# A change to a kernel

A Trainium2 kernel in raw Bass. Each change is traced through the code before it is run; then its result is given, and at the end why.

## The inputs

From the reference program:

~~~python
D_MODEL = 1024
BATCH = 1
SEQ = 1024
DEPTH = 1
CHUNK = 64
N_LEFT_CHUNKS = 8
LEFT = N_LEFT_CHUNKS * CHUNK
BAND = (N_LEFT_CHUNKS + 1) * CHUNK
ATTN_HEADS = 8
HEAD_DIM = 64
D_ATTN = ATTN_HEADS * HEAD_DIM
MAX_REL = 256
N_REL = 2 * MAX_REL + 1
D_CONV = D_MODEL - D_ATTN
CONV_WIDTH = 31
N_BRANCHES = 2
D_IN = 2 * D_CONV + 3 * D_ATTN + N_BRANCHES * D_MODEL
N_EXPERTS = 16
N_GROUPS = 4
EXPERTS_PER_GROUP = N_EXPERTS // N_GROUPS
TOP_K = 2
D_FF_EXPERT = 512
ALPHA = (2.0 * DEPTH) ** 0.25
BETA = (8.0 * DEPTH) ** -0.25
LN_EPS = 1e-5
kernel_name = "hybrid_conv_chunkattn_grouped_moe_deepnorm"
_drawn_inputs = setup_inputs
def setup_inputs(seed: int = 0) -> dict:
    key = jax.random.key(seed)
    ks = jax.random.split(key, 24)
    L, D = DEPTH, D_MODEL
    nrm = lambda k, shape, s: jax.random.normal(k, shape, jnp.float32) * s
    return {
        "x": nrm(ks[0], (BATCH, SEQ, D), 1.0),
        "w_in": nrm(ks[1], (L, D, D_IN), D ** -0.5),
        "b_in": nrm(ks[2], (L, D_IN), 0.02),
        "w_dw": nrm(ks[3], (L, CONV_WIDTH, D_CONV), CONV_WIDTH ** -0.5),
        "b_dw": nrm(ks[4], (L, D_CONV), 0.02),
        "ln_conv_g": 1.0 + nrm(ks[5], (L, D_CONV), 0.02),
        "ln_conv_b": nrm(ks[6], (L, D_CONV), 0.02),
        "w_conv_out": nrm(ks[7], (L, D_CONV, D), D_CONV ** -0.5),
        "rel_bias": nrm(ks[8], (L, ATTN_HEADS, N_REL), 0.1),
        "w_attn_out": nrm(ks[9], (L, D_ATTN, D), D_ATTN ** -0.5),
        "w_o": nrm(ks[10], (L, D, D), BETA * D ** -0.5),
        "b_o": nrm(ks[11], (L, D), 0.02),
        "ln1_g": 1.0 + nrm(ks[12], (L, D), 0.02),
        "ln1_b": nrm(ks[13], (L, D), 0.02),
        "w_router": nrm(ks[14], (D, N_EXPERTS), D ** -0.5),
        "b_router": nrm(ks[15], (N_EXPERTS,), 0.01),
        "w_gate_up": nrm(ks[16], (L, N_EXPERTS, D, 2 * D_FF_EXPERT), D ** -0.5),
        "w_down": nrm(ks[17], (L, N_EXPERTS, D_FF_EXPERT, D), BETA * D_FF_EXPERT ** -0.5),
        "ln2_g": 1.0 + nrm(ks[18], (L, D), 0.02),
        "ln2_b": nrm(ks[19], (L, D), 0.02),
    }
def setup_inputs(seed=0):
    import zlib
    import numpy as np
    out = dict(_drawn_inputs(seed))
    spreads = {}
    factors = {'b_in': 3.246,
     'b_dw': 3.32,
     'ln_conv_g': 4.58,
     'ln_conv_b': 8.0,
     'rel_bias': 5.346,
     'ln2_g': 8.47,
     'ln2_b': 8.262,
     'b_router': 3.111}
    for name, (base, spread) in spreads.items():
        noise = np.random.default_rng([zlib.crc32(name.encode()), seed]).standard_normal(out[name].shape)
        drawn = base * np.exp(spread * noise) if base else spread * noise
        out[name] = __import__('jax').numpy.asarray(drawn.astype(out[name].dtype))
    for name, factor in factors.items():
        out[name] = (out[name] * factor).astype(out[name].dtype)
    return out
~~~

## The kernel

This version passes the check below. Parts that the changes do not touch are left out, as marked.

~~~python
import numpy as np
import concourse.bass as bass
from concourse import mybir
from contextlib import ExitStack
F32 = mybir.dt.float32
F32R = mybir.dt.float32r
I32 = mybir.dt.int32
U32 = mybir.dt.uint32
ALU = mybir.AluOpType
ACT = mybir.ActivationFunctionType
AX = mybir.AxisListType
P = 128
D = 1024
SEQ = 1024
KC = D // P
TT = SEQ // P
HALF = 512
DC = 512
CB = DC // P
# ... lines 20 to 24 left out
BANDW = BANDT * P
SCALE = HD ** -0.5
NE, NGRP, EPG = 16, 4, 4
FF = 512
FC = FF // P
MAX_TILES = NE + (2 * SEQ - 1) // P
TAB = 32
WROWS = KC + FC
ALPHA = 2.0 ** 0.25
EPS = 1e-5
MASKED = -1e30
RING, RAWS = 4, 2
# ... lines 37 to 42 left out
def block_columns():
# ... lines 44 to 51 left out
        cols += [gc + j, ga + j, o + j]
    cols += [wo + j for j in range(KC)]
# ... lines 54 to 66 stand in the diff
    c[:, C_EARLIER:C_EARLIER + 16] = np.tril(np.ones((4, 4)), -1).ravel()
    return c
# ... lines 69 to 75 stand in the diff
        arena = ctx.enter_context(nc.sbuf_tensor("arena", [P, ARENA], mybir.dt.uint8))
        base = nc.sbuf_base - ARENA
        KB = 1024
        def at(name, shape, dt, kb):
            size = int(np.prod(shape[1:])) * 4
            assert kb * KB + size <= ARENA, name
            return nc.alloc_sbuf_tensor_at(name, shape, dt, offset=base + int(kb * KB))
# ... lines 83 to 96 left out
        bias = at("bias", [P, 2, BANDW], F32, 184.5)
# ... lines 98 to 100 left out
        tapped = at("tapped", [P, SEQ], F32, 116)
# ... lines 102 to 116 left out
        x1 = at("x1", [P, TT, D], F32, 170)
        bo_b = at("bo_b", [P, D], F32, 152.5)
        g1_b = at("g1_b", [P, D], F32, 156.5)
        b1_b = at("b1_b", [P, D], F32, 160.5)
        wh2 = at("wh2", [P, 4, KC, P], F32R, 120)
        wl2 = at("wl2", [P, 4, KC, P], F32R, 136)
        x1t = at("x1t", [P, KC, P], F32, 164.5)
        cst = at("cst", [P, C_REST], F32, 152.5)
# ... lines 125 to 131 stand in the diff
        gu_l = at("gu_l", [P, 2, KC, 1024], F32R, 64)
        gu_raw = at("gu_raw", [P, 2, KC, 1024], F32, 64)
        dn_h = at("dn_h", [P, FC, 1024], F32R, 128)
        dn_l = at("dn_l", [P, FC, 1024], F32R, 144)
        dn_raw = at("dn_raw", [P, FC, 1024], F32, 160)
        xg = at("xg", [P, D], F32, 176)
        xgh = at("xgh", [P, D], F32R, 180)
        xgl = at("xgl", [P, D], F32R, 184)
        hb = at("hb", [P, FF], F32, 188)
        hbh = at("hbh", [P, FF], F32R, 190)
# ... lines 142 to 152 stand in the diff
            t = at(name, shape, dt, small)
            small += -(-int(np.prod(shape[1:])) * 4 // 32) * 32 / KB
            return t
        b_in_t = tiny("b_in_t", [P, 36])
# ... lines 157 to 162 stand in the diff
        rinv = tiny("rinv", [P, 2])
        st6 = tiny("st6", [P, 2, 6])
        mv = tiny("mv", [P, TT, 2])
# ... lines 166 to 174 stand in the diff
        rows_i = tiny("rows_i", [P, NE], I32)
        br_b = tiny("br_b", [P, NE])
        ident_t = tiny("ident_t", [P, P])
        ident = ident_t[:]
        ps = ctx.enter_context(nc.psum_tensor("ps", [P, 8, HALF], F32))
        psf = ps[:, :, :].rearrange("p b n -> p (b n)")
        def sem(name):
            return ctx.enter_context(nc.semaphore(name))
        x_in = [sem(f"x_in{k}") for k in range(KC)]
        par_in = sem("par_in")
        raw_in = [sem(f"raw_in{r}") for r in range(RAWS)]
# ... lines 186 to 205 left out
        xres_in = [sem(f"xres_in{i}") for i in range(TT)]
        lnp_in = sem("lnp_in"); xres_ok = sem("xres_ok"); tap_p = sem("tap_p"); zero_ok = sem("zero_ok"); zero_out = sem("zero_out")
# ... lines 208 to 214 stand in the diff
            s, r = divmod(n - N_GLU, N_SEG)
            if 0 <= s < 2 and r < 2:
                eng.wait_ge(v_done, TT * (s + 1))
            elif n >= FIRST_WO:
                eng.wait_ge(wo_done, TT)
            else:
                eng.wait_ge(blk_used, blk(n))
# ... lines 222 to 231 left out
        with nc.Block() as block:
            @block.sync
            def _(sp):
# ... lines 235 to 248 left out
                sp.dma_start(ident, consts[:, C_ID:C_ID + P]).then_inc(par_in, 16)
# ... lines 250 to 253 left out
                after = {N_GLU + 6: 1, N_GLU + N_SEG + 4: 2, FIRST_OUT: 3}
                for n in range(RAWS, FIRST_WO + 4 + RAWS):
# ... lines 256 to 265 stand in the diff
                for t in range(TT):
                    if t == 3:
                        sp.wait_ge(m_lo, KC)
                    sp.dma_start(x1[:, t, :], x[P * t:P * t + P, :]).then_inc(xres_in[t], 16)
                for n in range(FIRST_WO + 4 + RAWS, N_BLOCKS):
                    load_block(n)
                sp.wait_ge(xres_ok, TT)
                sp.dma_start(cst[:], consts[:, C_TRI:C_WIDTH]).then_inc(wr_in, 16)
                sp.dma_start(wr_t[:], w_r).then_inc(wr_in, 16)
                sp.dma_start(br_b[:], b_r.partition_broadcast(P)).then_inc(wr_in, 16)
                sp.wait_ge(wo_done, TT)
                moe_parts["load_expert_0"](sp)
# ... lines 278 to 288 stand in the diff
                    hi, lo = (wh2[:, own], wl2[:, own]) if own >= 0 else (wh[:, n % RING], wl[:, n % RING])
                    pool.wait_ge(raw_in[n % RAWS], 16 * (n // RAWS + 1))
# ... lines 291 to 294 left out
                    pool.tensor_scalar(hi, raw[:, n % RAWS], 1.0, 1.0, ALU.mult, ALU.mult).then_inc(w_hi, 1)
                    pool.wait_ge(w_hi, n + 1)
                    pool.tensor_tensor(lo, raw[:, n % RAWS], hi, ALU.subtract).then_inc(w_lo, 1)
                def conv_taps(j, k0, k1):
                    pool.wait_ge(u_ready, j + 1)
                    for k in range(k0, k1):
                        tap, w = u[:, j, k:k + SEQ], dw_t[:, j, k:k + 1]
                        if k == 0:
                            pool.tensor_scalar(cv[:, j, :], tap, w, cpar[:, 0, j:j + 1], ALU.mult, ALU.add).then_inc(conv_p, 1)
                        else:
                            if k > 1:
                                pool.wait_ge(conv_p, k)
                            pool.tensor_scalar(tapped[:], tap, w, 1.0, ALU.mult, ALU.mult).then_inc(tap_p, 1)
                            pool.wait_ge(tap_p, k)
                            pool.wait_ge(conv_p, k)
                            pool.tensor_tensor(cv[:, j, :], cv[:, j, :], tapped[:], ALU.add).then_inc(conv_p, 1)
# ... lines 311 to 317 stand in the diff
                    split_block(N_GLU + 5 + 2 * i)
                for n in range(N_GLU + 10, FIRST_WO + 4):
# ... lines 320 to 324 left out
            def _(pe):
# ... lines 326 to 329 left out
                def weights_left(n, bank):
                    pe.wait_ge(w_lo, n + 1)
                    s = n % RING
                    for k in range(KC):
                        if n == 0:
                            pe.wait_ge(x_lo, k + 1)
                        for h in range(2):
                            c = slice(HALF * h, HALF * h + HALF)
                            last = mm3(ps[:, bank + h, :], wh[:, s, k], wl[:, s, k], xh[:, k, c], xl[:, k, c],
                                       k == 0, k == KC - 1)
                    return last
                for j in range(CB):
                    if j >= 2:
                        pe.wait_ge(u_ready, j - 1)
                    bank = 4 * (j % 2)
                    weights_left(2 * j, bank).then_inc(blk_used, 1)
                    weights_left(2 * j + 1, bank + 2).then_inc(blk_used, 1)
                def project_v(s):
# ... lines 348 to 350 left out
                    for t in range(TT):
# ... lines 352 to 359 left out
                        for k in range(KC):
                            last = mm3(ps[:, 4 + t % 4, 0:2 * P], xh[:, k, c], xl[:, k, c],
                                       wh[:, r:r + 2, k, :], wl[:, r:r + 2, k, :], k == 0, k == KC - 1)
                        last.then_inc(v_done, 1)
                def project_qk(b):
# ... lines 365 to 367 left out
                    for i in range(2):
                        pe.wait_ge(w_lo, n + i + 1)
                        r = (n + i) % RING
                        for h in range(2):
                            c = slice(HALF * h, HALF * h + HALF)
                            for k in range(KC):
                                last = mm3(ps[:, 2 * i + h, :], wh[:, r, k], wl[:, r, k], xh[:, k, c], xl[:, k, c],
                                           k == 0, k == KC - 1)
                            last.then_inc(blk_used if h else qk_half, 1)
                def scores(n, h):
# ... lines 378 to 383 left out
                    for k0 in range(0, nt * P, HALF):
                        w = min(HALF, nt * P - k0)
                        kk = slice(P * kt + k0, P * kt + k0 + w)
                        last = mm3(ps[:, 2 * h + k0 // HALF, 0:w], qh[r, q], ql[r, q], kh[r, kk], kl[r, kk], True, True)
# ... lines 388 to 498 left out
            def _(act):
# ... lines 500 to 586 left out
                for j in range(CB + 1):
                    if j < CB:
# ... lines 589 to 591 left out
                        act.activation(act_u[j % 2][:], cv[:, j, :], ACT.Silu, scale=cpar[:, 1, j:j + 1],
                                       bias=cpar[:, 2, j:j + 1]).then_inc(silu_done, 1)
# ... lines 594 to 609 left out
                for j in range(KC):
                    src = mixa if j < 4 else mixb
                    act.activation(mh[:, j, :], src[:, j % 4, :], ACT.Copy).then_inc(m_hi, 1)
                for t in range(TT + 1):
                    if t < TT:
                        act.wait_ge(st_ok, t + 1)
                        act.activation(rstd[:, t:t + 1], mv[:, t, 1:2], ACT.Sqrt, bias=eps[:]).then_inc(sd_ok, 1)
# ... lines 617 to 619 left out
            @block.vector
            def _(dve):
# ... lines 622 to 628 stand in the diff
                    a = 4 * (j % 2)
                    dve.scalar_tensor_tensor(out=u[:, j, PAD:], in0=psf[:, HALF * a:HALF * a + SEQ],
                                             scalar=b_in_t[:, j:j + 1], in1=sig[:, j % 2, :],
                                             op0=ALU.add, op1=ALU.mult).then_inc(u_ready, 1)
                def conv_taps(j, k0, k1):
                    dve.wait_ge(u_ready, j + 1)
                    for k in range(k0, k1):
                        tap, w = u[:, j, k:k + SEQ], dw_t[:, j, k:k + 1]
                        if k == 0:
                            dve.tensor_scalar(cv[:, j, :], tap, w, cpar[:, 0, j:j + 1], ALU.mult, ALU.add).then_inc(conv_d, 1)
# ... lines 639 to 671 left out
                def transposed_lo(n):
                    for j in range(chunks(n % TT)):
                        bank, cols, w = chunk(n, j)
# ... lines 675 to 777 left out
                for g in range(2):
                    for t in range(TT):
# ... lines 780 to 783 left out
                        dve.wait_ge(wo_done, i + 1)
                        if g == 0:
                            dve.wait_ge(xres_ok, t + 1)
                        dve.tensor_tensor(x1[:, t, c], x1[:, t, c], ps[:, i % 4, :], ALU.add).then_inc(wo_add, 1)
                        if g:
                            dve.wait_ge(wo_add, i + 1)
                            finish_row(t)
                moe_parts["vector"](dve)
# ... lines 792 to 824 stand in the diff
    by_te = lambda a: a.rearrange("p (t e) -> p t e", e=NE)
    by_g = lambda a: a.rearrange("p (g e) -> p g e", e=EPG)
    prob, t1, both, rk, pick0, pick1, pos, tot = (rt[:, i, :] for i in range(8))
    picks = (pick0, pick1)
    s8 = rt[:, 8, :].rearrange("p (i n) -> p i n", n=16)
    s32 = rt[:, 9, :].rearrange("p (i n) -> p i n", n=32)
    def load(eng, row, i):
        return eng.value_load(tab[0:1, row, bass.ds(i, 1)], min_val=0, max_val=NE - 1 if row == T_E else 1)
    def ends(eng):
        total = eng.value_load(cum_i[0:1, NE - 1:NE], min_val=NE, max_val=MAX_TILES)
        end2 = eng.value_load(ends_i[0:1, 0:1], min_val=NE - 2, max_val=MAX_TILES - 2)
        end1 = eng.value_load(ends_i[0:1, 1:2], min_val=NE - 1, max_val=MAX_TILES - 1)
        return total, end2, end1
    def when(eng, row, i, static, then):
        if static is not None:
            if static:
                then()
            return
        flag = load(eng, row, i)
        with eng.If(flag > 0):
            then()
        eng.nop()
    def split_gu(i):
        return True if isinstance(i, int) and i == 0 else None
    def split_dn(i):
        return {0: False, 1: True}.get(i) if isinstance(i, int) else None
    def load_gu(sp, e, par, rows_before=None):
        for j in range(4):
# ... lines 853 to 856 left out
            sp.dma_start(gu_raw[:, par, 2 * j:2 * j + 2, :], wexp[e][:, 2 * j:2 * j + 2, :]).then_inc(gu_in[j], 16)
    def load_dn(sp, e):
        sp.dma_start(dn_raw[:], wexp[e][:, KC:WROWS, :]).then_inc(dn_in, 16)
    def sync_part(sp):
        sp.wait_ge(wo_done, 2 * TT)
        load_gu(sp, 1, 1)
        sp.wait_ge(lg_done, TT)
        sp.wait_ge(x1_out, 16 * TT)
        load_dn(sp, 0)
        sp.wait_ge(ids_done, 2)
        sp.wait_ge(tables, 1)
        for e in range(1, NE):
# ... lines 869 to 894 stand in the diff
            pool.wait_ge(idc, i + 1)
            pool.sem_inc(id_set, 1)
# ... lines 897 to 909 stand in the diff
        step(1, False)
        step(2)
        with pool.Fori(3, MAX_TILES) as i:
# ... lines 913 to 929 stand in the diff
                pool.wait_ge(f_ln, t + 1)
                pool.tensor_tensor(xf[:, t, :], xf[:, t, :], g2_b[:], ALU.mult).then_inc(f_gp, 1)
                pool.wait_ge(f_gp, POOL_G.index(t) + 1)
            else:
                pool.wait_ge(f_g, t + 1 - sum(r < t for r in POOL_G))
            pool.tensor_tensor(xf[:, t, :], xf[:, t, :], b2_b[:], ALU.add).then_inc(f_ok, 1)
    def transpose_x1(pe, t):
        pe.wait_ge(x1_ok, t + 1)
        if t:
            pe.wait_ge(xt_rc, t)
        for k in range(KC):
            last = pe.transpose(psf[:, 4 * HALF + P * k:4 * HALF + P * k + P], x1[:, t, P * k:P * k + P], ident)
        last.then_inc(xt_r, 1)
    def logits(pe, t):
# ... lines 944 to 946 left out
        for k in range(KC):
            last = pe.matmul(ps[:, 6, NE * t:NE * t + NE], x1t[:, k, :], wr_t[:, k, :], start=k == 0, stop=k == KC - 1)
        last.then_inc(lg_done, 1)
# ... lines 950 to 953 left out
    def tensor_part(pe):
        pe.wait_ge(m_ready, 1)
        pe.matmul(ps[:, 3, 0:P], tri, both, start=True, stop=True)
        pe.matmul(ps[:, 4, 0:P], ones[:], both, start=True, stop=True).then_inc(pos_done, 1)
# ... lines 958 to 964 stand in the diff
        total, end2, end1 = ends(pe)
        def transpose_x(i):
            pe.wait_ge(gath, i * 16 + 16)
            if not (isinstance(i, int) and i == 0):
                pe.wait_ge(tx_lo, i)
            for k in range(KC):
                last = pe.transpose(psf[:, P * k:P * k + P], xg[:, P * k:P * k + P], ident)
            last.then_inc(tx_done, 1)
        def up(i):
# ... lines 974 to 980 stand in the diff
                               gu_h[:, bass.ds(par, 1), k, c], gu_l[:, bass.ds(par, 1), k, c], k == 0, k == KC - 1)
                if k % 2:
                    last.then_inc(gu_rows, 1)
        def transpose_h(i):
# ... lines 985 to 987 left out
            for k in range(FC):
                last = pe.transpose(ps[:, 4, P * k:P * k + P], hb[:, P * k:P * k + P], ident)
            last.then_inc(th_done, 1)
# ... lines 991 to 997 stand in the diff
                for h in range(2):
                    c = slice(HALF * h, HALF * h + HALF)
                    last = mm3(pe, ps[:, 6 + h, :], hbh[:, P * k:P * k + P], hbl[:, P * k:P * k + P],
                               dn_h[:, k, c], dn_l[:, k, c], k == 0, k == FC - 1)
            last.then_inc(dn_done, 1)
# ... lines 1003 to 1017 left out
            pe.nop()
# ... lines 1019 to 1035 stand in the diff
            act.wait_ge(lg_done, t)
        act.activation(x1t[:, :, :].rearrange("p k c -> p (k c)"), psf[:, 4 * HALF:6 * HALF], ACT.Copy).then_inc(xt_rc, 1)
    def scalar_part(act):
        act.wait_ge(r_exp_in, 1)
        act.activation(prob, prob, ACT.Exp).then_inc(r_exp, 1)
        def gu_high(e, par, rows):
            for k in rows:
                act.wait_ge(gu_in[k // 2], e * 16 + 16)
                act.activation(gu_h[:, par, k, :], gu_raw[:, par, k, :], ACT.Copy).then_inc(gu_hi, 1)
        act.wait_ge(wo_done, 2 * TT)
# ... lines 1046 to 1048 left out
        total, end2, end1 = ends(act)
# ... lines 1050 to 1054 left out
        def down_rows(i, first=False, before=None):
            e = 0 if first else load(act, T_E, i - 1)
            act.wait_ge(dn_in, e * 16 + 16)
            if not first:
                act.wait_ge(dn_done, i - 1 if before is None else before)
            for k in range(FC):
                act.activation(dn_h[:, k, :], dn_raw[:, k, :], ACT.Copy).then_inc(dn_hi, 1)
# ... lines 1062 to 1066 left out
        def gate_rows(i, rows):
            e, par = load(act, T_E, i), load(act, T_NEXT, i)
            gu_high(e + 1, bass.ds(par, 1), rows)
# ... lines 1070 to 1074 left out
        def step(i):
            first = isinstance(i, int) and i == 0
# ... lines 1077 to 1085 left out
        with act.Fori(3, MAX_TILES) as i:
            with act.If(i < total):
                step(i)
# ... lines 1089 to 1101 stand in the diff
    def vector_part(dve):
        count = [0]
        V = nc.vector
        def link(ins):
            count[0] += 1
            ins.then_inc(rchain, 1)
            dve.wait_ge(rchain, count[0])
        def over(a, n, m):
            return a.unsqueeze(2).broadcast_to([P, n, m])
# ... lines 1111 to 1125 left out
        top = s8[:, 0, 0:TT]
# ... lines 1127 to 1133 left out
        link(V.scalar_tensor_tensor(out=t1, in0=rk, scalar=1.5, in1=p, op0=ALU.is_lt, op1=ALU.mult))
        gs, gr = s32[:, 0, :], s32[:, 1, :]
        link(V.reduce_sum(gs, by_g(t1), AX.X))
        rank(gr, gs, 8, big[:, 0:128], big[:, 128:256])
        link(V.tensor_scalar(gr, gr, 0.5, None, ALU.is_lt))
        for c, pick in enumerate(picks):
# ... lines 1140 to 1145 stand in the diff
        n_e, nt, cum, base = (s8[:, i, :] for i in range(1, 5))
        link(V.reduce_sum(n_e, tot_et, AX.X))
        cmp7 = big[:, 0:NE * 7].rearrange("p (e k) -> p e k", k=7)
        link(V.tensor_tensor(cmp7, over(n_e, NE, 7), thr.unsqueeze(1).broadcast_to([P, NE, 7]), ALU.is_gt))
# ... lines 1150 to 1160 left out
        for c, pick in enumerate(picks):
            hi, lo, q = s8[:, 5, 0:TT], s8[:, 6, 0:TT], s8[:, 7, 0:TT]
            link(V.tensor_tensor(t1, pick, pos, ALU.mult))
            link(V.reduce_sum(lo, by_te(t1), AX.X))
            link(V.tensor_tensor(by_te(t1), by_te(pick), base.unsqueeze(1).broadcast_to([P, TT, NE]), ALU.mult))
            link(V.reduce_sum(hi, by_te(t1), AX.X))
            c8 = big[:, 0:TT * 7].rearrange("p (t k) -> p t k", k=7)
            link(V.tensor_tensor(c8, over(lo, TT, 7), thr.unsqueeze(1).broadcast_to([P, TT, 7]), ALU.is_ge))
# ... lines 1169 to 1178 stand in the diff
        et, fst, fl = s32[:, 0, :], s32[:, 1, :], s32[:, 2, :]
        ie = big[:, 0:TAB * NE].rearrange("p (i e) -> p i e", e=NE)
        link(V.tensor_tensor(ie, over(iota[:, 0:TAB], TAB, NE), cum.unsqueeze(1).broadcast_to([P, TAB, NE]), ALU.is_ge))
        link(V.reduce_sum(et, ie, AX.X))
# ... lines 1183 to 1189 left out
        link(V.tensor_copy(tab[:, T_SPLIT_DN, 1:TAB], fst[:, 0:TAB - 1]))
        link(V.scalar_tensor_tensor(out=tab[:, T_SPLIT_GU, :], in0=et, scalar=NE - 1.5, in1=fst, op0=ALU.is_lt, op1=ALU.mult))
        link(V.tensor_scalar(rows_i[:], cum, -1.0, 4.0, ALU.add, ALU.mult))
        link(V.tensor_scalar(ends_i[:, 0:1], cum[:, NE - 1:NE], -2.0, None, ALU.add))
# ... lines 1194 to 1206 stand in the diff
            dve.wait_ge(tx_hi, i + 1)
# ... lines 1208 to 1230 stand in the diff
            when(dve, T_SPLIT_DN, i, split_dn(i), lambda: down_rows(i, static and i == 1))
            if not (static and i < 2):
# ... lines 1233 to 1239 stand in the diff
        with dve.Fori(3, MAX_TILES) as i:
            with dve.If(i < total):
                step(i)
            dve.nop()
        when(dve, T_SPLIT_DN, total, None, lambda: down_rows(total))
# ... lines 1245 to 1257 stand in the diff
            dve.bn_aggr(mv[:, t, :], st6[:]).then_inc(f_mv, 1)
        def normalise(t):
            dve.wait_ge(f_sd, t + 1)
            dve.reciprocal(rstd[:, t:t + 1], rstd[:, t:t + 1]).then_inc(f_rs, 1)
            dve.wait_ge(f_rs, t + 1)
            dve.scalar_tensor_tensor(out=nmr[:, t:t + 1], in0=mv[:, t, 0:1], scalar=-1.0, in1=rstd[:, t:t + 1],
                                     op0=ALU.mult, op1=ALU.mult).then_inc(f_nm, 1)
        def scale_row(t):
            dve.wait_ge(f_ln, t + 1)
            dve.tensor_tensor(xf[:, t, :], xf[:, t, :], g2_b[:], ALU.mult).then_inc(f_g, 1)
# ... lines 1268 to 1274 stand in the diff
                scale_row(t - 2)
        dve.wait_ge(f_g, TT - len(POOL_G))
        dve.wait_ge(f_ok, TT - 1)
        dve.tensor_tensor(xf[:, TT - 1, :], xf[:, TT - 1, :], b2_b[:], ALU.add).then_inc(f_ok, 1)
# ... lines 1279 to 1281 left out
def laid_out(x, w_in, b_in, w_dw, b_dw, ln_conv_g, ln_conv_b, w_conv_out, rel_bias, w_attn_out, w_o, b_o,
# ... lines 1283 to 1290 left out
    wexp = np.concatenate([np.asarray(w_gate_up)[0].reshape(NE, KC, P, 2 * FF), np.asarray(w_down)[0].reshape(NE, FC, P, D)], 1)
# ... lines 1292 to 1312 left out
~~~

## The check

Each version is built for the chip and then run in the instruction-level simulator with its race detector on. The run must end, and the outputs must be finite and agree with the reference within bounds. A version can fail by a data race, a semaphore race, a deadlock, NaN or inf, wrong values, a read of memory that it has not written, or a refusal by the build. The simulator fills memory that was never written with NaN and refuses most reads of bytes that still belong to an earlier tile.

## Change 1, to the kernel above

~~~diff
--- before.py
+++ after.py
@@ -54,13 +54,15 @@
     return cols
 C_ID, C_TRI, C_IOTA, C_TOK, C_THR, C_UPTO, C_BEFORE, C_EARLIER = 0, 128, 256, 384, 392, 400, 656, 720
 C_WIDTH = 736
+C_SPARE = C_THR + 7
 C_REST = C_WIDTH - C_TRI
 def constants():
     c = np.zeros((P, C_WIDTH), np.float32)
     c[:, C_ID:C_ID + P] = np.eye(P)
     c[:, C_TRI:C_TRI + P] = np.triu(np.ones((P, P)), 1)
     c[:, C_IOTA:C_IOTA + P] = np.arange(P)[None, :]
-    c[:, C_TOK:C_TOK + TT] = np.arange(P)[:, None] + P * np.arange(TT)[None, :]
+    c[:, C_TOK:C_TOK + TT] = 1 + np.arange(P)[:, None] + P * np.arange(TT)[None, :]
+    c[:, C_SPARE] = 1 + SEQ + np.arange(P)
     c[:, C_THR:C_THR + 7] = P * np.arange(1, 8)[None, :]
     c[:, C_UPTO:C_UPTO + NE * NE] = np.tril(np.ones((NE, NE))).ravel()
     c[:, C_BEFORE:C_BEFORE + TT * TT] = np.tril(np.ones((TT, TT)), -1).ravel()
@@ -69,7 +71,7 @@
 def encoder_layer(nc, xT, x, wblk, b_in, dw, dwb, lncg, lncb, relb, b_o, ln1_g, ln1_b,
                   w_r, b_r, wexp, ln2_g, ln2_b, consts, out):
     x1_dram = nc.dram_tensor("x1_rows", (SEQ, D), F32, kind="Internal").ap()
-    y_dram = nc.dram_tensor("y_slots", (MAX_TILES * P, D), F32, kind="Internal").ap()
+    acc_dram = nc.dram_tensor("acc_rows", (SEQ + P, D), F32, kind="Internal").ap()
     ctx = ExitStack()
     with ctx:
         ARENA = 207 * 1024 + 512
@@ -125,7 +127,7 @@
         wr_t = at("wr_t", [P, KC, NE], F32, 155)
         ones = at("ones", [P, P], F32, 155.5)
         hot_a = at("hot_a", [P, 2, TT, P], F32, 128)
-        hot_b = at("hot_b", [P, 2, TT, TAB], F32, 136)
+        hot_b = at("hot_b", [P, 2, TT, 2, TAB], F32, 147)
         rt = at("rt", [P, 10, P], F32, 138)
         big = at("big", [P, TT * NE * TT], F32, 143)
         gu_h = at("gu_h", [P, 2, KC, 1024], F32R, 0)
@@ -142,11 +144,8 @@
         hbl = at("hbl", [P, FF], F32R, 192)
         ys = at("ys", [P, D], F32, 194)
         xf = at("xf", [P, TT, D], F32, 0)
-        y1 = at("y1", [P, TT, D], F32, 32)
-        y2 = at("y2", [P, TT, D], F32, 64)
         g2_b = at("g2_b", [P, D], F32, 96)
         b2_b = at("b2_b", [P, D], F32, 100)
-        diag = at("diag", [P, 2, TT, P], F32, 104)
         small = 204.5
         def tiny(name, shape, dt=F32):
             nonlocal small
@@ -157,6 +156,7 @@
         cpar = tiny("cpar", [P, 3, CB])
         dw_t = tiny("dw_t", [P, CB, CW])
         eps = tiny("eps", [P, 1])
+        eps2 = tiny("eps2", [P, 1])
         mx = tiny("mx", [P, 2])
         nmx = tiny("nmx", [P, 2])
         rs = tiny("rs", [P, 2])
@@ -166,9 +166,11 @@
         rstd = tiny("rstd", [P, TT])
         nmr = tiny("nmr", [P, TT])
         wgt = tiny("wgt", [P, 2, TT])
-        slot_i = tiny("slot_i", [P, 2, TT], I32)
         ids_i = tiny("ids_i", [P, TAB], I32)
         id_now = tiny("id_now", [P, 1], I32)
+        to_i = tiny("to_i", [P, TAB], I32)
+        to_now = tiny("to_now", [P, 1], I32)
+        w_slot = tiny("w_slot", [P, TAB])
         tab = tiny("tab", [P, 5, TAB], I32)
         cum_i = tiny("cum_i", [P, NE], I32)
         ends_i = tiny("ends_i", [P, 2], I32)
@@ -208,7 +210,7 @@
         wo_done = sem("wo_done"); wo_add = sem("wo_add")
         st_ok = sem("st_ok"); var_ok = sem("var_ok"); sd_ok = sem("sd_ok"); rst_ok = sem("rst_ok")
         ln_g = sem("ln_g"); x1_ok = sem("x1_ok")
-        x1_out = sem("x1_out"); wr_in = sem("wr_in")
+        x1_out = sem("x1_out"); acc_out = sem("acc_out"); wr_in = sem("wr_in")
         def blk(n):
             return n + 1 - sum(2 for s in range(2) if n > N_GLU + N_SEG * s)
         def wait_used(eng, n):
@@ -256,10 +258,9 @@
                     load_block(n)
                     if n in after:
                         load_bias(after[n])
-                    for i in range(NE + 2 * (n - RAWS), min(NE + 2 * (n - RAWS) + 2, MAX_TILES)):
-                        if i == NE:
-                            sp.wait_ge(zero_ok, 1)
-                        sp.dma_start(y_dram[P * i:P * i + P, :], tapped[:]).then_inc(zero_out, 16)
+                    if n == RAWS:
+                        sp.wait_ge(zero_ok, 1)
+                        sp.dma_start(acc_dram[SEQ:SEQ + P, :], tapped[:]).then_inc(zero_out, 16)
                 sp.wait_ge(blk_used, blk(FIRST_WO - 1))
                 for dst, src in ((bo_b, b_o), (g1_b, ln1_g), (b1_b, ln1_b)):
                     sp.dma_start(dst[:], src.partition_broadcast(P)).then_inc(lnp_in, 16)
@@ -278,11 +279,13 @@
                 for t in range(TT):
                     sp.wait_ge(x1_ok, t + 1)
                     sp.dma_start(x1_dram[P * t:P * t + P, :], x1[:, t, :]).then_inc(x1_out, 16)
+                    sp.dma_start(acc_dram[P * t:P * t + P, :], x1[:, t, :]).then_inc(acc_out, 16)
                 moe_parts["sync"](sp)
             @block.gpsimd
             def _(pool):
                 pool.memset(tapped[:], 0.0).then_inc(zero_ok, 1)
                 pool.memset(eps[:], EPS).then_inc(init_p, 1)
+                pool.memset(eps2[:], EPS / ALPHA ** 2).then_inc(init_p, 1)
                 pool.memset(u[:, :, 0:PAD], 0.0).then_inc(init_p, 1)
                 def split_block(n):
                     own = n - FIRST_WO - RING
@@ -311,7 +314,7 @@
                 for n in range(N_GLU + 4):
                     split_block(n)
                 pool.wait_ge(par_in, 96)
-                pool.wait_ge(zero_out, 16 * (MAX_TILES - NE))
+                pool.wait_ge(zero_out, 16)
                 for i in range(3):
                     conv_taps(CB - 1, 10 * i, min(10 * i + 10 + i // 2, CW))
                     split_block(N_GLU + 4 + 2 * i)
@@ -622,7 +625,7 @@
                 for k in range(KC):
                     dve.wait_ge(x_hi, k + 1)
                     dve.tensor_tensor(xl[:, k, :], xraw[:, k, :], xh[:, k, :], ALU.subtract).then_inc(x_lo, 1)
-                dve.wait_ge(init_p, 2)
+                dve.wait_ge(init_p, 3)
                 dve.wait_ge(par_in, 96)
                 def glu(j):
                     dve.wait_ge(sig_ready, j + 1)
@@ -792,33 +795,34 @@
     return nc
 T_E, T_PAR, T_NEXT, T_SPLIT_DN, T_SPLIT_GU = range(5)
 POOL_G = (1, 3, 5)
+POOL_GU, POOL_DN = (2, 5, 7), (1, 3)
 def moe(nc, sem, m):
     (x1, x1t, hot_a, hot_b, wr_t, ones, rt, big, gu_h, gu_l, gu_raw, dn_h, dn_l, dn_raw, xg, xgh, xgl, hb, hbh, hbl, ys,
-     xf, y1, y2, diag, g2_b, b2_b, cst, eps, st6, mv, rstd, nmr, wgt, slot_i, ids_i, id_now, tab, cum_i, ends_i, rows_i, br_b,
+     xf, g2_b, b2_b, cst, eps2, st6, mv, rstd, nmr, wgt, ids_i, id_now, to_i, to_now, w_slot, tab, cum_i, ends_i, rows_i, br_b,
      ps, psf, ident) = (m[k] for k in (
          "x1 x1t hot_a hot_b wr_t ones rt big gu_h gu_l gu_raw dn_h dn_l dn_raw xg xgh xgl hb hbh hbl ys "
-         "xf y1 y2 diag g2_b b2_b cst eps st6 mv rstd nmr wgt slot_i ids_i id_now tab cum_i ends_i rows_i br_b "
+         "xf g2_b b2_b cst eps2 st6 mv rstd nmr wgt ids_i id_now to_i to_now w_slot tab cum_i ends_i rows_i br_b "
          "ps psf ident").split())
-    wexp, ln2_g, ln2_b, out, x1_dram, y_dram = (m[k] for k in "wexp ln2_g ln2_b out x1_dram y_dram".split())
-    wr_in, wo_done, x1_ok, x1_out, xres_ok = (m[k] for k in "wr_in wo_done x1_ok x1_out xres_ok".split())
+    wexp, ln2_g, ln2_b, out, x1_dram, acc_dram = (m[k] for k in "wexp ln2_g ln2_b out x1_dram acc_dram".split())
+    wr_in, wo_done, x1_ok, x1_out, acc_out, xres_ok = (m[k] for k in "wr_in wo_done x1_ok x1_out acc_out xres_ok".split())
     gu_in = [sem(f"gu_in{j}") for j in range(4)]; dn_in = sem("dn_in")
-    gu_hi = sem("gu_hi"); gu_lo = sem("gu_lo")
-    dn_hi = sem("dn_hi"); dn_lo = sem("dn_lo")
+    gu_hi = sem("gu_hi"); gu_lo_d = sem("gu_lo_d"); gu_lo_p = sem("gu_lo_p")
+    dn_hi = sem("dn_hi"); dn_lo_d = sem("dn_lo_d"); dn_lo_p = sem("dn_lo_p")
     xt_r = sem("xt_r"); xt_rc = sem("xt_rc"); lg_done = sem("lg_done")
     rchain = sem("rchain"); r_exp = sem("r_exp"); r_exp_in = sem("r_exp_in")
     m_ready = sem("m_ready"); pos_done = sem("pos_done"); hot = sem("hot"); ids_done = sem("ids_done")
     tables = sem("tables"); ids_ok = sem("ids_ok")
-    idc = sem("idc"); id_set = sem("id_set"); gath = sem("gath")
+    idc = sem("idc"); toc = sem("toc"); to_set = sem("to_set"); slots_ok = sem("slots_ok"); id_set = sem("id_set"); gath = sem("gath")
     tx_done = sem("tx_done"); tx_hi = sem("tx_hi"); tx_lo = sem("tx_lo"); gu_rows = sem("gu_rows")
     silu_ok = sem("silu_ok"); h_ok = sem("h_ok")
     th_done = sem("th_done"); th_hi = sem("th_hi"); th_lo = sem("th_lo"); dn_done = sem("dn_done")
     y_ok = sem("y_ok"); y_out = sem("y_out")
-    ln2_in = sem("ln2_in"); xf_in = [sem(f"xf_in{i}") for i in range(TT)]; y_in = [sem(f"y_in{i}") for i in range(TT)]
-    f_diag = sem("f_diag"); f_sum = sem("f_sum"); f_gp = sem("f_gp"); f_b = sem("f_b"); f_st = sem("f_st"); f_mv = sem("f_mv"); f_sd = sem("f_sd")
+    ln2_in = sem("ln2_in"); xf_in = [sem(f"xf_in{i}") for i in range(TT)]
+    f_gp = sem("f_gp"); f_st = sem("f_st"); f_mv = sem("f_mv"); f_sd = sem("f_sd")
     f_rs = sem("f_rs"); f_nm = sem("f_nm"); f_ln = sem("f_ln"); f_g = sem("f_g"); f_ok = sem("f_ok"); f_out = sem("f_out")
     def const(c, n):
         return cst[:, c - C_TRI:c - C_TRI + n]
-    tri, iota, tok, thr = const(C_TRI, P), const(C_IOTA, P), const(C_TOK, TT), const(C_THR, 7)
+    tri, iota, tok, thr, spare = const(C_TRI, P), const(C_IOTA, P), const(C_TOK, TT), const(C_THR, 7), const(C_SPARE, 1)
     upto = const(C_UPTO, NE * NE).rearrange("p (a b) -> p a b", b=NE)
     before = const(C_BEFORE, TT * TT).rearrange("p (a b) -> p a b", b=TT)
     earlier = const(C_EARLIER, 16).rearrange("p (a b) -> p a b", b=4)
@@ -869,26 +873,34 @@
             if e + 1 < NE:
                 load_gu(sp, e + 1, (e + 1) % 2,
                         sp.value_load(rows_i[0:1, e - 1:e], min_val=0, max_val=4 * MAX_TILES - 4))
-            sp.wait_ge(dn_lo, FC * e)
+            sp.wait_ge(dn_lo_d, 2 * e)
+            sp.wait_ge(dn_lo_p, 2 * e)
             load_dn(sp, e)
         total = sp.value_load(cum_i[0:1, NE - 1:NE], min_val=NE, max_val=MAX_TILES)
         sp.wait_ge(gu_rows, 4 * total)
         sp.dma_start(g2_b[:], ln2_g.partition_broadcast(P)).then_inc(ln2_in, 16)
         sp.dma_start(b2_b[:], ln2_b.partition_broadcast(P)).then_inc(ln2_in, 16)
+        sp.wait_ge(y_out, total * 16)
         for t in range(TT):
-            sp.dma_start(xf[:, t, :], x1_dram[P * t:P * t + P, :]).then_inc(xf_in[t], 16)
+            sp.dma_start(xf[:, t, :], acc_dram[P * t:P * t + P, :]).then_inc(xf_in[t], 16)
         for t in range(TT):
             sp.wait_ge(f_ok, t + 1)
             sp.dma_start(out[P * t:P * t + P, :], xf[:, t, :]).then_inc(f_out, 16)
         sp.wait_ge(f_out, 16 * TT)
-    def gu_low(eng, e, par):
+    def dn_low(eng, e, rows, done):
+        for k in rows:
+            eng.wait_ge(dn_hi, e * 4 + (k + 1))
+            eng.tensor_tensor(dn_l[:, k, :], dn_raw[:, k, :], dn_h[:, k, :], ALU.subtract).then_inc(done, 1)
+    def gu_low(eng, e, par, rows, done):
+        for k in rows:
+            eng.wait_ge(gu_hi, e * 8 + (k + 1))
+            eng.tensor_tensor(gu_l[:, par, k, :], gu_raw[:, par, k, :], gu_h[:, par, k, :], ALU.subtract).then_inc(done, 1)
+    def pool_part(pool):
         for k in range(KC):
-            eng.wait_ge(gu_hi, e * KC + (k + 1))
-            eng.tensor_tensor(gu_l[:, par, k, :], gu_raw[:, par, k, :], gu_h[:, par, k, :], ALU.subtract).then_inc(gu_lo, 1)
-    def pool_part(pool):
-        gu_low(pool, 0, 0)
+            gu_low(pool, 0, 0, (k,), gu_lo_p if k in POOL_GU else gu_lo_d)
         pool.wait_ge(ids_ok, 1)
         pool.wait_ge(x1_out, 16 * TT)
+        pool.wait_ge(acc_out, 16 * TT)
         pool.wait_ge(xt_r, TT)
         def gather(i):
             pool.tensor_copy(id_now[:], ids_i[:, i:i + 1] if isinstance(i, int) else ids_i[:, bass.ds(i, 1)]).then_inc(idc, 1)
@@ -897,13 +909,29 @@
             pool.indirect_dma_start(out=xg[:], out_offset=None, in_=x1_dram,
                                     in_offset=bass.IndirectOffsetOnAxis(ap=id_now[:, 0:1], axis=0)).then_inc(gath, 16)
         def store(i):
+            if not (isinstance(i, int) and i == 0):
+                pool.wait_ge(y_out, i * 16)
+            pool.tensor_copy(to_now[:], to_i[:, i:i + 1] if isinstance(i, int) else to_i[:, bass.ds(i, 1)]).then_inc(toc, 1)
+            pool.wait_ge(toc, i + 1)
             pool.wait_ge(y_ok, i + 1)
-            pool.dma_start(y_dram[bass.ds(i * P, P), :], ys[:]).then_inc(y_out, 16)
+            pool.sem_inc(to_set, 1)
+            pool.indirect_dma_start(out=acc_dram, out_offset=bass.IndirectOffsetOnAxis(ap=to_now[:, 0:1], axis=0),
+                                    in_=ys[:], in_offset=None, compute_op=ALU.add).then_inc(y_out, 16)
+        def down_rows(i, first=False):
+            e = 0 if first else load(pool, T_E, i - 1)
+            dn_low(pool, e, POOL_DN, dn_lo_p)
+        def gate_rows(i, rows, first=False):
+            e, par = (0, 1) if first else (load(pool, T_E, i), load(pool, T_NEXT, i))
+            gu_low(pool, e + 1, par if first else bass.ds(par, 1), rows, gu_lo_p)
         def step(i, has_store=True):
             pool.wait_ge(tx_done, i + 1)
             gather(i + 1)
+            first = isinstance(i, int) and i == 0
+            when(pool, T_SPLIT_DN, i, split_dn(i), lambda: down_rows(i, isinstance(i, int) and i == 1))
             if has_store:
                 store(i - 2)
+            when(pool, T_SPLIT_GU, i, split_gu(i), lambda: gate_rows(i, POOL_GU, first))
+        pool.wait_ge(slots_ok, 1)
         gather(0)
         total, end2, end1 = ends(pool)
         step(0, False)
@@ -913,17 +941,13 @@
             with pool.If(i < total):
                 step(i)
             pool.nop()
+        when(pool, T_SPLIT_DN, total, None, lambda: down_rows(total))
         store(end2)
         store(end1)
         pool.wait_ge(y_out, end1 * 16 + 16)
         pool.sem_inc(id_set, 1)
         pool.wait_ge(gath, total * 16 + 16)
         pool.sem_inc(id_set, 1)
-        for t in range(TT):
-            for c, y in enumerate((y1, y2)):
-                pool.indirect_dma_start(out=y[:, t, :], out_offset=None, in_=y_dram,
-                                        in_offset=bass.IndirectOffsetOnAxis(ap=slot_i[:, c, t:t + 1], axis=0)
-                                        ).then_inc(y_in[t], 16)
         pool.wait_ge(ln2_in, 32)
         for t in range(TT - 1):
             if t in POOL_G:
@@ -958,7 +982,7 @@
         for c in range(2):
             pe.wait_ge(hot, c + 1)
             for t in range(TT):
-                last = pe.matmul(ps[:, 5, 0:TAB], hot_a[:, c, t, :], hot_b[:, c, t, :], start=c == 0 and t == 0,
+                last = pe.matmul(ps[:, 5, 0:2 * TAB], hot_a[:, c, t, :], hot_b[:, c, t].rearrange("p a i -> p (a i)"), start=c == 0 and t == 0,
                                  stop=c == 1 and t == TT - 1)
             last.then_inc(ids_done, 1)
         pe.wait_ge(tables, 1)
@@ -974,7 +998,10 @@
             e, par = load(pe, T_E, i), load(pe, T_PAR, i)
             pe.wait_ge(tx_lo, i + 1)
             for k in range(KC):
-                pe.wait_ge(gu_lo, e * KC + (k + 1))
+                if k in POOL_GU:
+                    pe.wait_ge(gu_lo_p, e * len(POOL_GU) + (POOL_GU.index(k) + 1))
+                else:
+                    pe.wait_ge(gu_lo_d, e * (KC - len(POOL_GU)) + (k - sum(r < k for r in POOL_GU) + 1))
                 for h in range(2):
                     c = slice(HALF * h, HALF * h + HALF)
                     last = mm3(pe, ps[:, 2 + h, :], xgh[:, P * k:P * k + P], xgl[:, P * k:P * k + P],
@@ -991,7 +1018,8 @@
         def down(i):
             e = load(pe, T_E, i)
             pe.wait_ge(th_lo, i + 1)
-            pe.wait_ge(dn_lo, e * FC + FC)
+            pe.wait_ge(dn_lo_d, e * 2 + 2)
+            pe.wait_ge(dn_lo_p, e * 2 + 2)
             if not (isinstance(i, int) and i == 0):
                 pe.wait_ge(y_ok, i)
             for k in range(FC):
@@ -1019,17 +1047,6 @@
         down(end2)
         transpose_h(end1)
         down(end1)
-        pe.wait_ge(y_ok, end1 + 1)
-        for t in range(TT):
-            pe.wait_ge(f_diag, 2 * t + 2)
-            pe.wait_ge(y_in[t], 32)
-            if t >= 4:
-                pe.wait_ge(f_b, t - 3)
-            for h in range(2):
-                for c, y in enumerate((y1, y2)):
-                    last = pe.matmul(ps[:, 2 * (t % 4) + h, :], diag[:, c, t, :], y[:, t, HALF * h:HALF * h + HALF],
-                                     start=c == 0, stop=c == 1)
-            last.then_inc(f_sum, 1)
     def copy_x1t(act, t):
         act.wait_ge(xt_r, t + 1)
         if t:
@@ -1089,13 +1106,9 @@
             act.nop()
         when(act, T_SPLIT_DN, total, None, lambda: down_rows(total, before=end1))
         h_t(end1)
-        act.wait_ge(gu_rows, 4 * total)
-        for t in range(TT):
-            for c in range(2):
-                act.activation(diag[:, c, t, :], ident, ACT.Copy, scale=wgt[:, c, t:t + 1]).then_inc(f_diag, 1)
         for t in range(TT):
             act.wait_ge(f_mv, t + 1)
-            act.activation(rstd[:, t:t + 1], mv[:, t, 1:2], ACT.Sqrt, bias=eps[:]).then_inc(f_sd, 1)
+            act.activation(rstd[:, t:t + 1], mv[:, t, 1:2], ACT.Sqrt, bias=eps2[:]).then_inc(f_sd, 1)
             act.wait_ge(f_nm, t + 1)
             act.activation(xf[:, t, :], xf[:, t, :], ACT.Identity, scale=rstd[:, t:t + 1],
                            bias=nmr[:, t:t + 1]).then_inc(f_ln, 1)
@@ -1140,6 +1153,13 @@
             link(V.scalar_tensor_tensor(out=by_g(pick), in0=by_g(rk), scalar=float(c), in1=over(gr, 32, EPG),
                                         op0=ALU.is_equal, op1=ALU.mult))
         V.tensor_tensor(both, pick0, pick1, ALU.add).then_inc(m_ready, 1)
+        for c, pick in enumerate(picks):
+            link(V.tensor_tensor(t1, p, pick, ALU.mult))
+            link(V.reduce_sum(wgt[:, c, :], by_te(t1), AX.X))
+        link(V.tensor_tensor(top, wgt[:, 0, :], wgt[:, 1, :], ALU.add))
+        link(V.reciprocal(top, top))
+        link(V.scalar_tensor_tensor(out=wgt[:, :, :], in0=wgt[:, :, :], scalar=1.0 / ALPHA,
+                                    in1=top.unsqueeze(1).broadcast_to([P, 2, TT]), op0=ALU.mult, op1=ALU.mult))
         dve.wait_ge(pos_done, 1)
         link(V.tensor_copy(tot, ps[:, 4, 0:P]))
         tot_et = tot.rearrange("p (t e) -> p e t", e=NE)
@@ -1169,10 +1189,11 @@
             link(V.reduce_sum(q, c8, AX.X))
             link(V.tensor_tensor(hi, hi, q, ALU.add))
             link(V.scalar_tensor_tensor(out=lo, in0=q, scalar=-float(P), in1=lo, op0=ALU.mult, op1=ALU.add))
-            link(V.scalar_tensor_tensor(out=slot_i[:, c, :], in0=hi, scalar=float(P), in1=lo, op0=ALU.mult, op1=ALU.add))
-            link(V.tensor_tensor(hot_b[:, c], iota[:, 0:TAB].unsqueeze(1).broadcast_to([P, TT, TAB]), over(hi, TT, TAB),
+            mine, w_mine = hot_b[:, c, :, 0, :], hot_b[:, c, :, 1, :]
+            link(V.tensor_tensor(mine, iota[:, 0:TAB].unsqueeze(1).broadcast_to([P, TT, TAB]), over(hi, TT, TAB),
                                  ALU.is_equal))
-            link(V.tensor_tensor(hot_b[:, c], hot_b[:, c], over(tok, TT, TAB), ALU.mult))
+            link(V.tensor_tensor(w_mine, mine, over(wgt[:, c, :], TT, TAB), ALU.mult))
+            link(V.tensor_tensor(mine, mine, over(tok, TT, TAB), ALU.mult))
             V.tensor_tensor(hot_a[:, c], iota.unsqueeze(1).broadcast_to([P, TT, P]), over(lo, TT, P),
                             ALU.is_equal).then_inc(hot, 1)
             dve.wait_ge(hot, c + 1)
@@ -1194,13 +1215,12 @@
         link(V.tensor_scalar(ends_i[:, 1:2], cum[:, NE - 1:NE], -1.0, None, ALU.add))
         V.tensor_copy(cum_i[:], cum).then_inc(tables, 1)
         dve.wait_ge(ids_done, 2)
-        V.tensor_copy(ids_i[:], ps[:, 5, 0:TAB]).then_inc(ids_ok, 1)
-        for c, pick in enumerate(picks):
-            link(V.tensor_tensor(t1, p, pick, ALU.mult))
-            link(V.reduce_sum(wgt[:, c, :], by_te(t1), AX.X))
-        link(V.tensor_tensor(top, wgt[:, 0, :], wgt[:, 1, :], ALU.add))
-        link(V.reciprocal(top, top))
-        link(V.tensor_tensor(wgt[:, :, :], wgt[:, :, :], top.unsqueeze(1).broadcast_to([P, 2, TT]), ALU.mult))
+        V.tensor_scalar(ids_i[:], ps[:, 5, 0:TAB], -1.0, 0.0, ALU.add, ALU.max).then_inc(ids_ok, 1)
+        link(V.tensor_copy(w_slot[:], ps[:, 5, TAB:2 * TAB]))
+        link(V.tensor_scalar(et, ps[:, 5, 0:TAB], 0.5, spare, ALU.is_lt, ALU.mult))
+        V.scalar_tensor_tensor(out=to_i[:], in0=ps[:, 5, 0:TAB], scalar=-1.0, in1=et, op0=ALU.add, op1=ALU.add).then_inc(slots_ok, 1)
+        mine_gu = [k for k in range(KC) if k not in POOL_GU]
+        mine_dn = [k for k in range(FC) if k not in POOL_DN]
         dve.wait_ge(tables, 1)
         total, end2, end1 = ends(dve)
         def x_t(i):
@@ -1208,23 +1228,24 @@
             dve.tensor_tensor(xgl[:], psf[:, 0:SEQ], xgh[:], ALU.subtract).then_inc(tx_lo, 1)
         def down_rows(i, first=False):
             e = 0 if first else load(dve, T_E, i - 1)
-            for k in range(FC):
-                dve.wait_ge(dn_hi, e * FC + (k + 1))
-                dve.tensor_tensor(dn_l[:, k, :], dn_raw[:, k, :], dn_h[:, k, :], ALU.subtract).then_inc(dn_lo, 1)
+            dn_low(dve, e, mine_dn, dn_lo_d)
         def h_t(i):
             dve.wait_ge(th_hi, i + 1)
             dve.tensor_tensor(hbl[:], ps[:, 4, :], hbh[:], ALU.subtract).then_inc(th_lo, 1)
-        def gate_rows(i, first=False):
+        def gate_rows(i, rows, first=False):
             e, par = (0, 1) if first else (load(dve, T_E, i), load(dve, T_NEXT, i))
-            gu_low(dve, e + 1, par if first else bass.ds(par, 1))
+            gu_low(dve, e + 1, par if first else bass.ds(par, 1), rows, gu_lo_d)
         def gate(i):
             dve.wait_ge(silu_ok, i + 1)
             dve.tensor_tensor(hb[:], hb[:], ps[:, 3, :], ALU.mult).then_inc(h_ok, 1)
         def y(i):
             dve.wait_ge(dn_done, i + 1)
-            if not (isinstance(i, int) and i == 0):
+            if isinstance(i, int) and i == 0:
+                dve.wait_ge(slots_ok, 1)
+            else:
                 dve.wait_ge(y_out, i * 16)
-            dve.tensor_copy(ys[:], psf[:, 6 * HALF:8 * HALF]).then_inc(y_ok, 1)
+            w = w_slot[:, i:i + 1] if isinstance(i, int) else w_slot[:, bass.ds(i, 1)]
+            dve.tensor_scalar(ys[:], psf[:, 6 * HALF:8 * HALF], w, None, ALU.mult).then_inc(y_ok, 1)
         def step(i):
             static = isinstance(i, int)
             x_t(i)
@@ -1233,7 +1254,7 @@
                 y(i - 2)
             if not (static and i == 0):
                 h_t(i - 1)
-            when(dve, T_SPLIT_GU, i, split_gu(i), lambda: gate_rows(i, static and i == 0))
+            when(dve, T_SPLIT_GU, i, split_gu(i), lambda: gate_rows(i, mine_gu, static and i == 0))
             gate(i)
         for i in range(3):
             step(i)
@@ -1245,13 +1266,10 @@
         y(end2)
         h_t(end1)
         y(end1)
-        def combine(t):
+        def statistics(t):
             dve.wait_ge(xf_in[t], 16)
-            dve.wait_ge(f_sum, t + 1)
-            bank = 2 * (t % 4)
-            dve.scalar_tensor_tensor(out=xf[:, t, :], in0=xf[:, t, :], scalar=ALPHA,
-                                     in1=psf[:, HALF * bank:HALF * bank + D], op0=ALU.mult, op1=ALU.add).then_inc(f_b, 1)
-            dve.wait_ge(f_b, t + 1)
+            if t:
+                dve.wait_ge(f_mv, t)
             for h in range(2):
                 dve.bn_stats(st6[:, h, :], xf[:, t, HALF * h:HALF * h + HALF]).then_inc(f_st, 1)
             dve.wait_ge(f_st, 2 * t + 2)
@@ -1268,7 +1286,7 @@
         dve.wait_ge(ln2_in, 32)
         for t in range(TT + 2):
             if t < TT:
-                combine(t)
+                statistics(t)
             if 1 <= t <= TT:
                 normalise(t - 1)
             if t >= 2 and t - 2 not in POOL_G:
~~~

### Trace

1. Hunks in order.
- Constants: `C_SPARE` = 399, `tok` becomes token + 1, spare column 1025 + p.
- DRAM: `y_slots` is replaced by `acc_rows` [1152, 1024].
- SBUF: `hot_b` doubles and moves to 147 KB. `y1`, `y2`, `diag` and `slot_i` go. `eps2`, `to_i`, `to_now` and `w_slot` come.
- SP: one zero store; each x1 row is also stored with `acc_out`; `y_out` is awaited before `xf`.
- Pool: third `init_p` memset, `zero_out` wait of 16, scatter-add stores, and shares of `gu_l` and `dn_l`.
- PE: split low counters, 64-column bank 5 product, final combine removed.
- ACT: diag removed, `eps2` in the square root.
- DVE: weights computed earlier and scaled by 1/ALPHA, new index tables, scaled `ys`, statistics without combine.

2. Constants. `C_THR` occupies 392..398, so 399 is free before `C_UPTO` = 400. In `cst` it is column 271 of 608. No overlap.

3. Space. `rt` is 138..143, `big` 143..147, and `hot_b` is 2·8·2·32·4 = 4096 B, so 147..151, below `cst` at 152.5. The tiny tiles in bytes: 160+64+512+32+32+128+64+64+32+32+64+128+32+128+32+128+640+64+32+64+64+512 = 3008. From 204.5 to 207.5 KB there are 3072. It fits.

4. `hot_b` lifetime. It overlaps `wl2` (136..152), which is read before `wo_done` completes, and `dn_l` row 1 (148..152), now written by Pool. Pool's first `dn_low` is at step 1, after `slots_ok`, which DVE raises after `ids_done` 2. PE's reads are therefore over.

5. Index arithmetic. A filled slot gives token + 1: `ids_i` = token, `et` = 0, `to_i` = token. An empty one gives 0: `ids_i` = max(-1, 0) = 0, `et` = 1025 + p, `to_i` = 1024 + p, weight 0. Each partition's spare row differs, and a tile holds one expert, so a token stands once in it. The Trainium skill's DMA page warns that repeated indices within one accumulating scatter lose additions; no index repeats here. The maximum 1151 lies inside 1152 rows.

6. Arithmetic of the norm. x1 + y/ALPHA with EPS/ALPHA² equals the norm of ALPHA·x1 + y with EPS. `1.0 / ALPHA` in the weights and `eps2` agree.

7. DVE chain. The moved weight code uses `t1` and `top`, each step under `link`. `mine` is linked before `w_mine` reads it, and `w_mine` before `mine` is overwritten. `hot` follows both on the in-order chain. `et` is linked before `to_i`. `w_slot` is linked before `y(0)`. The remaining uses of `top` in the omitted lines cannot be seen; printed later code takes `s8` rows 1..7 only.

8. Split counters. `POOL_GU` has 3 rows and DVE 5; for e=0 Pool makes all eight, adding 5 to `gu_lo_d` and 3 to `gu_lo_p`. PE at k=3, e=0 waits `gu_lo_d` ≥ 3: rows 0, 1, 3. At k=7, e=1 it waits `gu_lo_p` ≥ 6. Could DVE's e=1 increments mix with Pool's e=0 ones? DVE first passes `x_t(0)`, which depends on Pool's `gather(0)`, issued later on Pool's FIFO. Down rows: 2 and 2, waits `e * 2 + 2`. Counts match.

9. Reuse of `dn_l`. Pool waits `dn_hi`, raised by ACT only after `dn_done`, so PE has finished with the previous expert. `gu_l` shares bytes with `gu_raw`; each row is subtracted in place by a single engine.

10. Deadlock test at step i. Pool gathers i+1, splits down rows for tile i-1, stores i-2 (`y_ok` ≥ i-1), then splits gate rows. DVE splits down rows, runs `y(i-2)` needing `y_out` ≥ 16(i-2), whose last store ran in Pool's step i-1. ACT's `dn_done` ≥ i-1 needs PE `down(i-2)`, which needs `y_ok` ≥ i-2, from DVE's step i-1. At the end, Pool's `down_rows(total)` waits ACT after `down(end2)`, whose low rows were split earlier. `tab` index total ≤ 31 is within 32. No cycle.

11. Stores. `to_now` is rewritten after `y_out` ≥ 16i; `ys` likewise. One scatter is in flight at a time, so the accumulate rule holds. Pool waited `zero_out` and `acc_out` beforehand. `xf` loads follow `y_out` total·16.

12. Init and tail. DVE waits `init_p` 3, covering the padding memset; other waits on it are not printed. With `combine` gone, `f_mv` ≥ t protects `st6`. ACT's lost `gu_rows` wait is covered through `xf_in`, whose loads SP issues after `gu_rows`.

13. New reader of `x1`: `sp.dma_start(acc_dram[...], x1[:, t, :]).then_inc(acc_out, 16)`. Who overwrites 170..202? Pool's `xg` at 176 comes after `pool.wait_ge(acc_out, 16 * TT)`. SP's `load_dn(sp, 0)` writes `dn_raw` at 160..176, hitting `x1[:, 0]` (170..174) and half of `x1[:, 1]` (174..178). Before it stand `wo_done`, `lg_done` and `sp.wait_ge(x1_out, 16 * TT)`. None is `acc_out`. No other wait on `acc_out` precedes this DMA on SP.

14. Does anything else close step 13? `x1_out` for t=7 is issued after the accumulator stores of rows 0 and 1. The Trainium skill's DMA page says that within one queue of one SDMA engine a later completion implies the earlier reads are finished; all are 128-partition copies over 16 engines. On silicon that argues for safety. As semaphores go, the `acc_out` reads of rows 0 and 1 and the `dn_raw` write are unordered, and a detector that takes ordering from semaphores reports them on every schedule.

15. Weighing. Indices, counts, space and the step pipeline close. The dynamic `w_slot` scalar operand is a smaller build risk. The foremost exposure is the `load_dn(sp, 0)` write over x1 rows still owned by accumulator stores that no wait covers. The forecast is a data race, tempered by the queue's read-order guarantee.

Verdict before the run: it fails with a data race (chance of passing: 42 in 100).

### Result

The version passed the check. It also gave the right result on a Trainium2 chip.

## Why change 1 passed

A near version failed with a data race:

~~~text
RaceCondition: Single-core race (core 0)
WRITE(to_now_132) without proper synchronization with prior op READ(to_now_132) that updates y_out to 16, but this WRITE only waited on y_out >= 0.
Prior Instruction I-1435 :  PL DMACopy out=[dt.float32@acc_rows_set:[[1024, 1152], [1, 1024]]] in=[dt.float32@ys_111_set:[[1024, 128], [1, 1024]], dt.int32@to_now_132_set:[[1, 128], [1, 1]], R[Pool_last_index_1433]] queue=qPoolDynamic mode=Copy oob_is_err=True cce_op=AluOpType.add single_packet=False ant_dge_precooked=False  update:S[y_out]+=16
[cut]
~~~

From that version to this one:

~~~diff
--- before.py
+++ after.py
@@ -813,5 +813,5 @@
     m_ready = sem("m_ready"); pos_done = sem("pos_done"); hot = sem("hot"); ids_done = sem("ids_done")
     tables = sem("tables"); ids_ok = sem("ids_ok")
-    idc = sem("idc"); toc = sem("toc"); slots_ok = sem("slots_ok"); id_set = sem("id_set"); gath = sem("gath")
+    idc = sem("idc"); toc = sem("toc"); to_set = sem("to_set"); slots_ok = sem("slots_ok"); id_set = sem("id_set"); gath = sem("gath")
     tx_done = sem("tx_done"); tx_hi = sem("tx_hi"); tx_lo = sem("tx_lo"); gu_rows = sem("gu_rows")
     silu_ok = sem("silu_ok"); h_ok = sem("h_ok")
@@ -910,7 +910,10 @@
                                     in_offset=bass.IndirectOffsetOnAxis(ap=id_now[:, 0:1], axis=0)).then_inc(gath, 16)
         def store(i):
+            if not (isinstance(i, int) and i == 0):
+                pool.wait_ge(y_out, i * 16)
             pool.tensor_copy(to_now[:], to_i[:, i:i + 1] if isinstance(i, int) else to_i[:, bass.ds(i, 1)]).then_inc(toc, 1)
             pool.wait_ge(toc, i + 1)
             pool.wait_ge(y_ok, i + 1)
+            pool.sem_inc(to_set, 1)
             pool.indirect_dma_start(out=acc_dram, out_offset=bass.IndirectOffsetOnAxis(ap=to_now[:, 0:1], axis=0),
                                     in_=ys[:], in_offset=None, compute_op=ALU.add).then_inc(y_out, 16)
@@ -1266,4 +1269,6 @@
         def statistics(t):
             dve.wait_ge(xf_in[t], 16)
+            if t:
+                dve.wait_ge(f_mv, t)
             for h in range(2):
                 dve.bn_stats(st6[:, h, :], xf[:, t, HALF * h:HALF * h + HALF]).then_inc(f_st, 1)
~~~

The weakest place is `to_now`, one [P, 1] index tile reused by every scatter. In the near version `store(i)` began with `pool.tensor_copy(to_now[:], ...)`, and the `y_ok` wait stood after it. That wait would have implied `y_out` ≥ 16i, because DVE's `y(i)` waits `dve.wait_ge(y_out, i * 16)`, but it came too late for the copy. The message names the pair: the write of `to_now` against the read by DMA I-1435, which raises `y_out` to 16, with only `y_out >= 0` waited. The write is likely `store(1)`'s copy.

This version puts `pool.wait_ge(y_out, i * 16)` first: for i=1 it requires 16, for i=2 it requires 32. The message decides that a later write of an index tile must be ordered after the indirect DMA's completion, although both issue from Pool. One scatter in flight at a time, which the Trainium skill's DMA page asks of accumulating DMAs that touch the same bytes, already held in the near version through the `y_ok` wait before each scatter; the added wait extends that order to the index copy.

The added `dve.wait_ge(f_mv, t)` similarly orders the rewrite of `st6` after `bn_aggr`. No message shown covers that pair. `pool.sem_inc(to_set, 1)` has no printed waiter.

The trace in hindsight. Step 14 went wrong, and step 15 built on it. The overlap in step 13 is real: `load_dn(sp, 0)` writes 160..176 KB over `x1` row 0 and the first half of row 1, and SP waits `x1_out`, not `acc_out`. But only the stores' reads must be finished. SP issues the `acc_out` stores of rows 0 and 1 before the `x1_out` store of row 7, and all are 128-partition copies on the same 16 engines. The DMA page's rule for one engine's queue is that a later completion guarantees that earlier reads are done. So `sp.wait_ge(x1_out, 16 * TT)` covers them.

The step stated this rule, then assumed that the detector ignores it and would report "on every schedule". Nothing printed supported that, and the pass contradicts it. Crediting the detector with the queue rule is likely, since no message names this pair.

Step 4 understated an overlap: `hot_b` at 147..151 also meets `dn_l` row 0 (144..148), which is DVE's share and later in its order. Step 11 closed the `to_now` risk correctly.

To carry over. When a single index tile feeds repeated indirect DMAs, check that the wait on the previous DMA's completion stands before the tile's rewrite, not merely before the next issue. When a buffer gains a second DMA reader, check whether a later DMA on the same queue and engines already proves its read finished.
